# A change to a kernel

A Trainium2 kernel in Tile. Each change is traced through the code before it is run; then its result is given, and at the end why.

## The inputs

From the reference program:

~~~python
D_MODEL = 1024
BATCH = 1
SEQ = 256
DEPTH = 2
CHUNK = 64
N_MEM = 256
ROPE_THETA = 10000.0
LN_EPS = 1e-5
POOL_GROUPS = 4
POOL_GROUP_DIM = 128
POOL_WINDOWS = (2, 4, 8, 16)
POOL_WIDTH = POOL_GROUPS * POOL_GROUP_DIM
ATT_HEADS = 8
ATT_HEAD_DIM = 64
ATT_WIDTH = ATT_HEADS * ATT_HEAD_DIM
IDX_HEADS = 8
IDX_HEAD_DIM = 64
TOPK_MAX = 256
Q_BLOCK = 128
MEM_HEADS = 4
MEM_HEAD_DIM = 128
MEM_WIDTH = MEM_HEADS * MEM_HEAD_DIM
N_BRANCH = 3
BRANCH_WIDTH = 512
IN_WIDTHS = (POOL_WIDTH, ATT_WIDTH, ATT_WIDTH, ATT_WIDTH, IDX_HEADS * IDX_HEAD_DIM,
             IDX_HEAD_DIM, IDX_HEADS, MEM_WIDTH, N_BRANCH * D_MODEL)
D_IN = sum(IN_WIDTHS)
N_EXPERTS = 16
N_GROUPS = 4
EXPERTS_PER_GROUP = N_EXPERTS // N_GROUPS
TOP_K_EXPERTS = 2
GROUP_SCORE_TOPK = 2
D_EXPERT = 512
MOE_BLOCK = 128
DN_ALPHA = (2 * DEPTH) ** 0.25
DN_BETA = (8 * DEPTH) ** -0.25
kernel_name = 'hybrid_pool_dsa_mem_moe_deepnorm'
_drawn_inputs = setup_inputs
def setup_inputs(seed: int = 0) -> dict:
    key = jax.random.key(seed)
    ks = jax.random.split(key, 20)
    f32 = jnp.float32
    nrm = lambda k, shape, scale: jax.random.normal(k, shape, f32) * scale
    return {
        'x': nrm(ks[0], (BATCH, SEQ, D_MODEL), 1.0),
        'mem': nrm(ks[1], (BATCH, N_MEM, D_MODEL), 1.0),
        'positions': jnp.broadcast_to(jnp.arange(SEQ, dtype=jnp.int32)[None], (BATCH, SEQ)),
        'w_in': nrm(ks[2], (DEPTH, D_MODEL, D_IN), D_MODEL ** -0.5),
        'b_in': nrm(ks[3], (DEPTH, D_IN), 0.02),
        'pool_w': nrm(ks[4], (DEPTH, POOL_GROUPS, POOL_GROUP_DIM, POOL_GROUP_DIM), POOL_GROUP_DIM ** -0.5),
        'pool_scale': 1.0 + nrm(ks[5], (DEPTH, POOL_WIDTH), 0.02),
        'w_mem_kv': nrm(ks[6], (DEPTH, D_MODEL, 2 * MEM_WIDTH), D_MODEL ** -0.5),
        'w_br': nrm(ks[7], (DEPTH, N_BRANCH, BRANCH_WIDTH, D_MODEL), DN_BETA * BRANCH_WIDTH ** -0.5),
        'w_out': nrm(ks[8], (DEPTH, D_MODEL, D_MODEL), DN_BETA * D_MODEL ** -0.5),
        'ln1_g': 1.0 + nrm(ks[9], (DEPTH, D_MODEL), 0.02),
        'ln1_b': nrm(ks[10], (DEPTH, D_MODEL), 0.02),
        'w_router': nrm(ks[11], (D_MODEL, N_EXPERTS), D_MODEL ** -0.5),
        'router_bias': nrm(ks[12], (N_EXPERTS,), 0.01),
        'w1': nrm(ks[13], (DEPTH, N_EXPERTS, D_MODEL, D_EXPERT), D_MODEL ** -0.5),
        'w3': nrm(ks[14], (DEPTH, N_EXPERTS, D_MODEL, D_EXPERT), D_MODEL ** -0.5),
        'w2': nrm(ks[15], (DEPTH, N_EXPERTS, D_EXPERT, D_MODEL), DN_BETA * D_EXPERT ** -0.5),
        'ln2_g': 1.0 + nrm(ks[16], (DEPTH, D_MODEL), 0.02),
        'ln2_b': nrm(ks[17], (DEPTH, D_MODEL), 0.02),
    }
def setup_inputs(seed=0):
    import zlib
    import numpy as np
    out = dict(_drawn_inputs(seed))
    spreads = {}
    factors = {'b_in': 3.962, 'pool_scale': 6.046}
    for name, (base, spread) in spreads.items():
        noise = np.random.default_rng([zlib.crc32(name.encode()), seed]).standard_normal(out[name].shape)
        drawn = base * np.exp(spread * noise) if base else spread * noise
        out[name] = __import__('jax').numpy.asarray(drawn.astype(out[name].dtype))
    for name, factor in factors.items():
        out[name] = (out[name] * factor).astype(out[name].dtype)
    return out
~~~

## The kernel

This version passes the check below. Parts that the changes do not touch are left out, as marked.

~~~python
import math
from contextlib import ExitStack
import numpy as np
import concourse.bacc as _bacc
import concourse.bass as bass
import concourse.tile as tile
from concourse import mybir
from concourse.bass_utils import run_bass_kernel_spmd
F32 = mybir.dt.float32
F32R = mybir.dt.float32r
BF = mybir.dt.bfloat16
I32 = mybir.dt.int32
U32 = mybir.dt.uint32
AF = mybir.ActivationFunctionType
OP = mybir.AluOpType
AX = mybir.AxisListType
PSUM = bass.MemoryType.PSUM
D = 1024
T = 256
NL = 2
NE = 16
CAP = 64
ALPHA = float((2 * NL) ** 0.25)
EPS = 1e-5
WINDOWS = (2, 4, 8, 16)
LOOK = 2
BACK = 1.25
POLL = 2
GLIM = 2.6
VLIM = 1.0
TOL = 0.2
R9, R3, R10, R13, R14, R18, R20 = 9, 3, 14, 16, 16, 20, 23
BORD = 0, 1, 2
AFF = 0, 2
PRE = 1
ROPE = 3.0
RJ = 14, 8, 8
MKP = 24, 20, 12
MKJ = (6, 'w1'), (6, 'w3'), (7, 'w1')
KEEP = 1
HOOK = None
C_ID, C_RK, C_I4, C_SGN, C_INVF, C_N = 0, 128, 192, 196, 197, 198
P_BC, P_PS, P_LN, P_RB, P_N = 0, 90, 98, 162, 178
L_WR, L_FIX, L_ONE, L_TRI, L_N = 0, 128, 192, 320, 448
B_IQ, B_Q, B_K, B_MQ, B_U, B_G, B_IKW, NB = 0, 4, 8, 12, 16, 20, 44, 45
class Clock:
    WAIT = 0.15
    SAME = {"P": 0.0, "V": 0.12, "A": 0.12, "G": 0.12}
    def __init__(self):
        self.c = {e: 0.0 for e in "PVAG"}
        self.w, self.r, self.banks, self.psum = {}, {}, {}, set()
    @staticmethod
    def _key(a):
        ap = a.ap
        lo = a.offset % ap[0][0]
        return a.tensor.name, lo, lo + sum((c - 1) * st for st, c in ap[1:]) + 1
    @staticmethod
    def _size(a):
        n = 1
        for _, c in a.ap[1:]:
            n *= c
        return n
    def when(self, a, e):
        n, lo, hi = self._key(a)
        return max([t + (self.WAIT if by != e else self.SAME[e]) for l, h, t, by in self.w.get(n, ()) if l < hi and lo < h], default=0.0)
    def now(self, e):
        return max(self.c[e], self.c["P"])
    def alloc(self, tag, bufs, t):
        b = self.banks.setdefault(tag, [None] * bufs)
        old = b[-bufs]
        n = t.tensor.name
        b.append(n)
        self.psum.add(n)
        self.w[n] = [(0, 1 << 20, self.r.get(old, 0.0), "")]
        return t
    def bank(self, tag, k):
        b = self.banks.get(tag)
        if b is None:
            return 0.0
        bufs = {"pj": 2, "at": 4, "tr": 2}[tag]
        return max(self.r.get(b[len(b) - bufs + i], 0.0) for i in range(k))
# ... lines 82 to 98 left out
    def add(self, e, outs, ins, kind):
        t = self.c[e]
        for a in ins + outs:
            t = max(t, self.when(a, e))
        t += self.cost(e, outs, ins, kind)
        self.c[e] = t
        for a in ins:
            n = a.tensor.name
            self.r[n] = max(self.r.get(n, 0.0), t)
        for a in outs:
            n, lo, hi = self._key(a)
            self.w[n] = [x for x in self.w.get(n, ()) if not (lo <= x[0] and x[1] <= hi)] + [(lo, hi, t, e)]
class Engine:
    def __init__(self, eng, key, clock):
        self.eng, self.key, self.clock = eng, key, clock
    def __getattr__(self, kind):
        f = getattr(self.eng, kind)
        def call(*args, **kw):
            aps = [a for a in args if hasattr(a, "tensor")]
            outs = [kw[k] for k in ("out", "accum_out") if k in kw]
            if "out" not in kw:
                outs.insert(0, aps.pop(0))
            ins = aps + [v for k, v in kw.items() if k not in ("out", "accum_out") and hasattr(v, "tensor")]
            self.clock.add(self.key, outs, ins, kind)
            r = f(*args, **kw)
            if HOOK is not None:
                HOOK(r, self.key, self.clock.c[self.key], outs[0].tensor.name)
            return r
        return call
def body(tc, out, xT, xtok, memT, pos, cst, par, lay, pw, vb, lnr, wi, wik, wm, wb, wo, w1, w3, w2):
# ... lines 129 to 131 left out
    V, S, G, PE = (Engine(e, k, clk) for e, k in ((nc.vector, "V"), (nc.scalar, "A"), (nc.gpsimd, "G"), (nc.tensor, "P")))
    ctx.enter_context(tc.manual_schedule())
    cp = ctx.enter_context(tc.tile_pool(name="cp", bufs=1))
    slots = ctx.enter_context(tc.tile_pool(name="slots", bufs=1))
    sm = ctx.enter_context(tc.tile_pool(name="sm", bufs=2))
    ps = ctx.enter_context(tc.tile_pool(name="ps", bufs=2, space=PSUM))
    def pj(name):
        return clk.alloc("pj", 2, ps.tile([128, 512], F32, name=name, tag="pj", bufs=2))
    def at(name):
        return clk.alloc("at", 4, ps.tile([128, 512], F32, name=name, tag="at", bufs=4))
    def tr(name):
        return clk.alloc("tr", 2, ps.tile([128, 512], F32, name=name, tag="tr", bufs=2))
    NH = 27
    fl_ = [f"H{i}" for i in range(NH)]
    held = {}
    stream = []
    live = {}
    nxt = [0]
    limit = [0]
    def take(name, shape, dt=F32):
        assert fl_, (name, sorted(held))
        h = fl_.pop(0)
        held[name] = h
        return slots.tile(shape, dt, name=name, tag=h)
    def again(slot, name, shape, dt=F32):
        return slots.tile(shape, dt, name=name, tag=held[slot])
    def pump():
        while nxt[0] < len(stream) and fl_ and len(live) < limit[0]:
            key, shape, src = stream[nxt[0]]
            t = take("ck_" + "_".join(map(str, key)), shape)
            if key == (NL - 1, "w2", NE // 2 - 1, 3):
                for n in range(2):
                    nc.sync.dma_start(t[:, 4 * n:4 * n + 4], src[:, 4 * n:4 * n + 4])
            else:
                nc.sync.dma_start(t, src)
            live[key] = t
            nxt[0] += 1
    def free(*names):
        for n in names:
            fl_.append(held.pop(n))
        pump()
    def ring(n):
        limit[0] = n
        pump()
    def get(*key):
        return live[key]
    def done(*key):
        live.pop(key)
        free("ck_" + "_".join(map(str, key)))
    def done_as(name, *key):
        live.pop(key)
        held[name] = held.pop("ck_" + "_".join(map(str, key)))
    def plan(l):
        def add(key, src, c):
            stream.append(((l,) + key, [128, src.shape[-1] // c, c], src.rearrange("p (k c) -> p k c", c=c)))
# ... lines 187 to 189 left out
        for nm in order:
# ... lines 191 to 213 left out
    C = cp.tile([128, C_N], F32, name="C")
    P = cp.tile([128, P_N], F32, name="P")
    ident = C[:, C_ID:C_ID + 128]
    tri = cp.tile([128, 128], BF, name="tri")
    ones = cp.tile([128, 128], BF, name="ones")
    half = cp.tile([128, 2], F32, name="half")
    gs8 = cp.tile([128, 2, 8], F32, name="gs8")
    Z = {}
    def bc1(a, n):
        return a.rearrange("p (o k) -> p o k", o=1).broadcast_to([128, n, a.shape[-1]])
    def bcl(a, n):
        return a.rearrange("p (k o) -> p k o", o=1).broadcast_to([128, a.shape[-1], n])
    def bias(l, b):
        return P[:, P_BC + l * NB + b:P_BC + l * NB + b + 1]
    def ln_col(l, w, k):
        o = P_LN + (l * 4 + w) * 8 + k
        return P[:, o:o + 1]
    queue = []
    chains = []
    flags = {}
    def run_chains(force=False):
        moved = True
        while moved:
# ... lines 237 to 249 left out
    def chain(g):
        chains.append([g, None])
    def flag(*names):
        return False, lambda: all(n in flags for n in names)
    def rdy(*aps, bank=None, n=1, e="P"):
        return True, lambda: (all(clk.when(a, e) <= clk.now(e) + (e != "P") * TOL for a in aps)
                              and (bank is None or clk.bank(bank, n) + clk.WAIT <= clk.now(e)))
    deferred = []
    def run_deferred():
        while deferred:
            deferred.pop(0)()
    def unit(view, a, b, fn):
        queue.append((first.pop() if first else split(view, a, b), fn))
        run_deferred()
        if len(queue) > LOOK:
            step()
    def step():
        (h, lo), fn = queue.pop(0)
        fn(h, lo)
        run_chains()
    def flush():
        while queue:
            run_deferred()
            step()
        run_deferred()
    def settle(upto=None):
        while chains and upto not in flags:
            n = len(chains), clk.c["P"]
            run_chains()
            if (len(chains), clk.c["P"]) == n:
                k = [c[1] for c in chains]
                run_chains(True)
                if k == [c[1] for c in chains]:
                    assert queue
                    flush()
    def split_x(raw, nm):
        hi = take(nm + "_h", [128, 8, 256], F32R)
        lo = take(nm + "_l", [128, 8, 256], F32R)
        for q in range(4):
            qs = slice(2 * q, 2 * q + 2)
            S.copy(hi[:, qs], raw[:, qs])
            V.tensor_tensor(lo[:, qs], raw[:, qs], hi[:, qs].bitcast(F32), op=OP.subtract)
        return hi, lo
    nsplit = [0]
    nmm = [0]
    def split(view, a, b, e=None):
        t = again(f"sp{nsplit[0] % 3}", "wsp", [128, 2, 1024], F32R)
        hi = t[:, 0, 0:a * b].rearrange("p (a b) -> p a b", b=b)
        lo = t[:, 1, 0:a * b].rearrange("p (a b) -> p a b", b=b)
        S.copy(hi, view)
        nsplit[0] += 1
        fast = clk.c["G"] + 2.3 < clk.c["P"] + GLIM and clk.c["V"] > clk.c["P"] + VLIM
        (e or (G if fast else V)).tensor_tensor(lo, view, hi.bitcast(F32), op=OP.subtract)
        return hi, lo
    def mm3(p, ah, al, bh, bl, first, last):
        PE.matmul(p, ah, bh, start=first, stop=False)
        PE.matmul(p, ah, bl, start=False, stop=False)
        PE.matmul(p, al, bh, start=False, stop=last)
        nmm[0] += 1
        if not last and nmm[0] % POLL == 0:
            run_chains()
    class Late:
        def __getitem__(self, i):
            while "x" not in flags:
                n = len(chains), clk.c["P"]
                run_chains()
                if "x" not in flags and (len(chains), clk.c["P"]) == n:
                    run_chains(True)
            return X["x"][i]
    def unit_cm(l, nm, i, c, x, evac, m=128, last=False):
        ck = get(l, nm, i)
        def fn(h, lo):
            p = pj(nm)[0:m, 0:256]
            for k in range(8):
                mm3(p, h[:, k], lo[:, k], x[0][:, k], x[1][:, k], k == 0, k == 7)
            evac(p)
        unit(ck[:, :, c * m:(c + 1) * m], 8, m, fn)
        if last:
            done(l, nm, i)
    def units_cm4(l, nm, x, evac, which=(0, 1)):
        for i in which:
            for c in range(2):
                def ev(p, b=2 * i + c):
                    evac(b, p)
                    if b == 3:
                        flags[nm] = 1
                unit_cm(l, nm, i, c, x, ev, last=c == 1)
    def units_tm(l, nm, x, evac):
        for hf in range(2):
            ck = get(l, nm, hf)
            box = []
            for u in range(2):
                def fn(h, lo, u=u, hf=hf, box=box):
                    if u == 0:
                        box.extend((at if hf else pj)(nm) for _ in range(2))
                    for i in range(2):
                        for kk in range(4):
                            k = 4 * u + kk
                            xs = slice(i * 128, (i + 1) * 128)
                            mm3(box[i][:, 0:256], x[0][:, k, xs], x[1][:, k, xs], h[:, kk], lo[:, kk], k == 0, k == 7)
                    if u == 1:
                        for i in range(2):
# ... lines 352 to 356 left out
    def swaps(s, t):
        for a, b in ((0, 32), (32, 0), (64, 96), (96, 64)):
            if a < 64:
                S.copy(s[a:a + 32], t[b:b + 32])
            else:
                V.tensor_copy(s[a:a + 32], t[b:b + 32])
                yield
    def rotate(t, s, nb):
        G.tensor_tensor(s, s, bc1(Z["sin"], nb), op=OP.mult)
        V.tensor_tensor(t, t, bc1(Z["cos"], nb), op=OP.mult)
        yield rdy(s, e="V")
        V.tensor_tensor(t, t, s, op=OP.add)
    def rstd_of(mv, meanwhile=None):
        ve = sm.tile([128, 2], F32, name="ve", tag="ve")
        y = sm.tile([128, 2], F32, name="yn", tag="yn")
        z = sm.tile([128, 2], F32, name="zn", tag="zn")
        V.tensor_scalar(ve, mv[:, :, 1], EPS, None, op0=OP.add)
        G.tensor_tensor(y, ve, half[:, 0:2], op=OP.pow)
        V.tensor_scalar(ve, mv[:, :, 1], EPS, -0.5, op0=OP.add, op1=OP.mult)
        if meanwhile is not None:
            meanwhile()
        V.tensor_tensor(z, y, y, op=OP.mult)
        V.tensor_tensor(z, z, ve, op=OP.mult)
        V.scalar_tensor_tensor(y, z, 1.5, y, op0=OP.add, op1=OP.mult)
        return y
    def load_gb(l, w, gb):
        o = (l * 4 + w) * D
        nc.sync.dma_start(gb, bass.AP(tensor=lnr.tensor, offset=lnr.offset + o, ap=[[0, 128], [D, 2], [1, D]]))
        return gb
    def row_pairs(nm, lhs, rhs, i):
        K = 128 * (i + 1)
        done_ = {}
        def box(h):
            if h % 4 == 0:
                for d in range(2):
                    done_[h + d] = at(nm).rearrange("p (a k) -> p a k", k=256)
                for hh in range(h, h + 4):
                    r = slice((hh % 2) * 64, (hh % 2) * 64 + 64)
                    PE.matmul(done_[h + hh % 2][:, (hh - h) // 2, 0:K], lhs[r, hh // 2, i * 128:(i + 1) * 128], rhs(r, hh),
                              start=True, stop=True)
            return done_[h]
        return box
    def spread(l, w, hf, bank):
        p = bank("ln")
        for kk in range(4):
            PE.transpose(p[:, kk * 128:(kk + 1) * 128], ln_col(l, w, 4 * hf + kk).broadcast_to([128, 128]), ident)
        return p
    def warm(n):
        p = at("warm")
        for i in range(n):
            PE.matmul(p.rearrange("p (a b) -> p a b", b=128)[:, 0:2], ones, bc1(ones, 2), start=True, stop=True)
# ... lines 408 to 422 left out
        for _ in range(3):
# ... lines 424 to 446 left out
    def begin_layer(l):
        if l:
            for i in range(3):
                held[f"sp{i}"] = fl_.pop(0)
        return {"mkv": take("mkv", [128, 2, 4, 256])}
    def begin_aux():
        for a in ("aux", "aux2", "aux3"):
            Z[a] = take(a, [128, 2048])
    xt = take("xt", [128, 2, D])
# ... lines 456 to 459 left out
    for hf in range(2):
# ... lines 461 to 463 left out
    live[key] = ck
# ... lines 465 to 474 left out
    rc = cp.tile([128, 2], F32, name="rc")
# ... lines 476 to 487 left out
    for hf in range(2):
# ... lines 489 to 495 left out
    X = {"x": x0}
# ... lines 497 to 511 left out
            V.tensor_copy(tri, Z["aux2"][:, 1536 + L_TRI:1536 + L_TRI + 128])
            flags["tri"] = 1
    def mk_units(l, mem, mkv, which=(0, 1)):
        units_cm4(l, "mk", mem, lambda c, p: S.copy(mkv[:, 0, c], p), which)
    for l in range(NL):
        E, ahead = ahead, {}
        def mem_units():
            mem = E["mem"]
            mkv = E["mkv"]
            if l == 0:
                mk_units(l, mem, mkv)
            mvv = mkv[:, 1].rearrange("p (i a) t -> p i (a t)", i=2)
            units_tm(l, "mv", mem, lambda i, hf, p: S.copy(mvv[:, i, hf * 256:(hf + 1) * 256], p))
# ... lines 525 to 536 left out
        aux, aux2, aux3 = Z["aux"], Z["aux2"], Z["aux3"]
# ... lines 538 to 544 left out
        iw = sm.tile([128, 2, 8], F32, name="iw", tag="iw", bufs=1)
        bmask = [aux[:, 512 + 256 * i:768 + 256 * i] for i in range(2)]
        def c_index():
# ... lines 548 to 566 left out
            for i in range(2):
                K = 128 * (i + 1)
# ... lines 569 to 588 left out
                for r in range(8):
                    m8 = sm.tile([128, 8], F32, name="m8", tag="m8")
# ... lines 591 to 609 left out
        def c_att():
# ... lines 611 to 613 left out
            for i in range(2):
                K = 128 * (i + 1)
                nk = i + 1
                mx = sm.tile([128, 8], F32, name="mx", tag="mx")
                nm = sm.tile([128, 8], F32, name="nm", tag="nm")
                su = sm.tile([128, 8], F32, name="su", tag="su")
# ... lines 620 to 669 left out
        def c_mem():
# ... lines 671 to 679 left out
            for i in range(2):
                ts_ = slice(i * 128, (i + 1) * 128)
                mx = sm.tile([128, 4], F32, name="mmx", tag="mmx")
                nm = sm.tile([128, 4], F32, name="mnm", tag="mnm")
                su = sm.tile([128, 4], F32, name="msu", tag="msu")
# ... lines 685 to 757 left out
        wrg = aux2[:, 1536:1664].rearrange("p (k e) -> p k e", e=16)
        wc = sm.tile([128, 32], F32, name="wc", tag="wc", bufs=1)
# ... lines 760 to 776 left out
        def ev_bias(t, b0):
            return lambda c, p: S.activation(t[:, c], p, AF.Identity, bias=bias(l, b0 + c))
        units_cm4(l, "iq", x, ev_bias(iq, B_IQ))
        def ev(p):
            S.activation(ikw, p, AF.Identity, bias=bias(l, B_IKW)[0:72])
            flags["ikw"] = 1
# ... lines 783 to 803 left out
        def gate(n, c):
            return gt[n][:, c]
# ... lines 806 to 826 left out
                    def ev(p, n=n, c=2 * cp_ + c):
                        raw = "att" not in flags or "memo" not in flags
                        S.activation(gate(n, c), p, AF.Identity if raw else AF.Sigmoid, bias=bias(l, B_G + 8 * n + c))
                        if raw:
                            raws.append(8 * n + c)
# ... lines 832 to 836 left out
        for at_, n in enumerate(BORD):
            for u in range(4):
                ck = get(l, "wb", 2 * at_ + u // 2)
                def fb(h, lo, at_=at_, n=n, u=u):
# ... lines 841 to 843 left out
                    if at_ == 2 and u % 2 == 0:
                        mg.append(take(f"mg_{u // 2}", [128, 2, 4, 256], F32R))
                        ring(R14)
                    p = (pj if u % 2 else tr)("wb").rearrange("p (a t) -> p a t", t=256)
                    for a in range(2):
                        for k in range(4):
# ... lines 850 to 856 left out
                    if at_ == 2:
                        V.tensor_tensor(m, m, t, op=OP.add)
                        def fin():
                            ms = slice(2 * (u % 2), 2 * (u % 2) + 2)
                            h, lo = mg[u // 2][:, 0, ms], mg[u // 2][:, 1, ms]
                            S.copy(h, m)
                            V.tensor_tensor(lo, m, h.bitcast(F32), op=OP.subtract)
                        deferred.append(fin)
                    if u == 3 and at_ < 2:
                        free(names[n], *[f"g{n}"] * (at_ == 1))
                unit(ck[:, :, 256 * (u % 2):256 * (u % 2) + 256], 4, 256, fb)
                if u % 2:
                    done(l, "wb", 2 * at_ + u // 2)
        st = sm.tile([128, 2, 4, 6], F32, name="st", tag="st", bufs=1)
        po = {}
        lg = []
        def router(g):
            def go():
                nT = aux2[:, 512 * (g % 3):512 * (g % 3) + 512].rearrange("p (k t) -> p k t", t=256)
                if g < 3:
                    yield rdy(xt[:, :, g * 256:(g + 1) * 256], bank="tr")
                p = tr("xtr")
                for i in range(2):
                    for kk in range(2):
                        k = 2 * g + kk
                        PE.transpose(p[:, kk * 256 + i * 128:kk * 256 + (i + 1) * 128],
                                     xt[:, i, k * 128:(k + 1) * 128], ident)
                if g < 3:
                    yield rdy(p, e="A")
                S.copy(nT.rearrange("p k t -> p (k t)"), p)
                if g < 3:
                    yield rdy(nT)
                if not lg:
                    lg.extend(pj("rt")[:, 0:16] for _ in range(2))
                for k in (2 * g, 2 * g + 1):
                    for i in range(2):
                        PE.matmul(lg[i], nT[:, k - 2 * g, i * 128:(i + 1) * 128], wrg[:, k], start=k == 0, stop=k == 7)
            return go()
        for g, kq in ((0, 0), (1, 0), (0, 1), (1, 1), (2, 0), (2, 1), (3, 0), (3, 1)):
            ck = get(l, "wo", g)
            def fo(h, lo, g=g, kq=kq):
                if (g, kq) == (0, 0):
                    run_deferred()
                    free(names[BORD[2]], f"g{BORD[0]}", f"g{BORD[2]}")
                    ring(R18)
                if kq == 0:
                    po[g] = [at("wo") for _ in range(2)]
                for i in range(2):
                    p = po[g][i][:, 0:256]
                    for kk in range(4):
                        k = 4 * kq + kk
                        ts_ = slice(i * 128, (i + 1) * 128)
                        mm3(p, mg[kq][:, 0, kk, ts_], mg[kq][:, 1, kk, ts_], h[:, kk], lo[:, kk], k == 0, k == 7)
                    if kq == 1:
                        xs = xt[:, i, g * 256:(g + 1) * 256]
                        V.scalar_tensor_tensor(xs, xs, ALPHA, p, op0=OP.mult, op1=OP.add)
                        V.bn_stats(st[:, i, g], xs)
                if kq == 1 and g < 3:
                    chain(router(g))
            unit(ck[:, 4 * kq:4 * kq + 4], 4, 256, fo)
            if kq == 1:
                done(l, "wo", g)
        flush()
        settle()
        free("sp0", "sp1", "sp2", "mg_0", "mg_1")
        ring(R20)
        list(router(3))
        held["xg"] = held.pop("aux2")
        mv = sm.tile([128, 2, 2], F32, name="mvar", tag="mvar")
        for i in range(2):
            V.bn_aggr(mv[:, i], st[:, i])
        nm = sm.tile([128, 2], F32, name="nmean", tag="mnm")
        nb = sm.tile([128, 2], F32, name="nb", tag="msu")
        lt = sm.tile([128, 2, 16], F32, name="lt", tag="r_a", bufs=1)
        def centred():
            V.tensor_scalar(nm, mv[:, :, 0], -1.0, None, op0=OP.mult)
            for i in range(2):
                V.scalar_tensor_tensor(lt[:, i], wc[:, 0:16], nm[:, i:i + 1], lg[i], op0=OP.mult, op1=OP.add)
        y = rstd_of(mv, centred)
        nh = [take("nh_h", [128, 2, D], F32R), take("nh_l", [128, 2, D], F32R)]
        warm(27)
        def rt(shape, name, dt=F32, tag=None):
            return sm.tile(shape, dt, name=name, tag=tag or "r_" + name, bufs=1)
        sco = rt([128, 2, 16], "sco", tag="wc")
        for i in range(2):
            V.scalar_tensor_tensor(lt[:, i], lt[:, i], y[:, i:i + 1], wc[:, 16:32], op0=OP.mult, op1=OP.add)
        V.tensor_tensor(nb, nm, y, op=OP.mult)
        S.activation(sco, lt, AF.Sigmoid)
        for i, h in ((0, 0), (1, 0), (0, 1), (1, 1)):
            cs = slice(h * 512, (h + 1) * 512)
            for dst in (nh[0], xt) if h == 0 else (nh[0],):
                S.activation(dst[:, i, cs], xt[:, i, cs], AF.Identity, bias=nb[:, i:i + 1], scale=y[:, i:i + 1])
            if h == 0:
                G.tensor_tensor(nh[1][:, i, cs], xt[:, i, cs], nh[0][:, i, cs].bitcast(F32), op=OP.subtract)
        bi = rt([128, 2, 16], "bi", tag="r_a")
        V.tensor_tensor(bi, sco, bc1(P[:, P_RB:P_RB + 16], 2), op=OP.add)
# ... lines 953 to 959 left out
        t1 = sm.tile([128, 8], F32, name="t1", tag="m8")
        t2 = sm.tile([128, 8], F32, name="t2", tag="mx")
# ... lines 962 to 970 left out
        ne = sm.tile([128, 2, 4], F32, name="ne", tag="su")
# ... lines 972 to 982 left out
        V.tensor_scalar(mb, val, float(np.float32(2.0e38)), None, op0=OP.is_equal)
# ... lines 984 to 993 left out
        gsl = sm.tile([128, 8], F32, name="gsl", tag="nm")
# ... lines 995 to 998 left out
        PT, PQ = {}, {}
        ppt = [sm.tile([128, 2, 256], F32R, name="Pq", tag="pq", bufs=1)]
        def slot():
            ppt.append(ppt.pop(0))
            return ppt[-1]
        def onehot(qd):
            Pq = PQ[qd] = slot()
            for i in range(2):
                V.tensor_tensor(Pq[:, i].rearrange("p (e r) -> p e r", r=64), bc1(C[:, C_RK:C_RK + 64], 4),
                                bcl(rkm[:, i, 4 * qd:4 * qd + 4], 64), op=OP.is_equal)
        def gather(qd, banks, c0=0, c1=8):
            Pq = PQ[qd]
            for c in range(c0, c1):
                o = banks[c % 2]("gx")[:, 0:256]
                for i in range(2):
                    for hl in range(2):
                        PE.matmul(o, nh[hl][:, i, c * 128:(c + 1) * 128], Pq[:, i],
                                  start=i == 0 and hl == 0, stop=i == 1 and hl == 1)
                if (c < 4 if qd == 0 else c % 2 == 0):
                    S.activation(xg[:, c], o, AF.Identity, bias=ln_col(l, 1, c), scale=ln_col(l, 0, c))
                else:
                    V.tensor_scalar(xg[:, c], o, ln_col(l, 0, c), ln_col(l, 1, c), op0=OP.mult, op1=OP.add)
        def gates_moe():
            tmp = sco
            V.tensor_tensor(tmp, mb, sco, op=OP.mult)
            ws = sm.tile([128, 2], F32, name="ws", tag="zn")
# ... lines 1025 to 1031 left out
            cm = sm.tile([128, 1], F32, name="cm", tag="ve")
            V.tensor_reduce(cm, rkv[:, 2], axis=AX.X, op=OP.max)
            V.tensor_scalar(fl, cm[0:1], float(CAP), None, op0=OP.is_gt)
        def slot_gates(qd):
            Pq = PQ[qd]
            p = pj("gs")
            for jj in range(2):
                for i in range(2):
                    PE.matmul(p[:, jj * 32:(jj + 1) * 32], Pq[:, i, jj * 128:(jj + 1) * 128],
                              Gs[0][:, i].rearrange("p h e -> p (h e)"), start=i == 0, stop=i == 1)
            for jj in range(2):
                j = 2 * qd + jj
                for a in range(2):
                    r, o = slice(64 * a, 64 * a + 64), jj * 32 + 2 * j + a
                    V.tensor_reduce(gsl[r, j:j + 1], p[r, o:o + 17:16], axis=AX.X, op=OP.add)
        def placement(qd):
            Pq = PQ.pop(qd)
            p = tr("pt")
            for jj in range(2):
                for i in range(2):
                    PE.transpose(p[:, jj * 256 + i * 128:jj * 256 + (i + 1) * 128],
                                 Pq[:, i, jj * 128:(jj + 1) * 128].bitcast(F32), ident)
            t = slot()
            V.tensor_copy(t, p.rearrange("p (j t) -> p j t", t=256))
            PT[qd] = t
        def overflow(acc):
            v_ = nc.values_load(fl[0:1, 0:1], min_val=0, max_val=1)
            with tc.If(v_ > 0):
# ... lines 1060 to 1068 left out
                for e in range(NE):
                    for f in range(4):
# ... lines 1071 to 1098 left out
                        for i in range(2):
                            for hf in range(2):
                                PE.matmul(acc[i][hf], ht[:, i * 128:(i + 1) * 128], w2t[:, hf * 512:(hf + 1) * 512],
                                          start=False, stop=False)
        acc = []
        def combine(j, yt, hf):
            if not acc:
                acc.extend([at("acc"), at("acc")] for _ in range(2))
            for i in range(2):
                for hl in range(2):
                    PE.matmul(acc[i][hf], PT[j // 2][:, j % 2, i * 128:(i + 1) * 128], yt[:, hl],
                              start=j == 0 and hl == 0, stop=j == NE // 2 - 2 and hl == 1)
                if j == NE // 2 - 2:
                    xs = xt[:, i, hf * 512:hf * 512 + 512]
                    V.scalar_tensor_tensor(xs, xs, ALPHA, acc[i][hf], op0=OP.mult, op1=OP.add)
        def combine_last(yt, a, b):
            for i in range(2):
                p = at("cb")[:, 0:b - a]
                sel = PT[3][:, 1, i * 128:(i + 1) * 128]
                if yt.dtype == F32:
                    PE.matmul(p, sel.bitcast(F32), yt[:, 0, a:b], start=True, stop=True)
                else:
                    for hl in range(2):
                        PE.matmul(p, sel, yt[:, hl, a:b], start=hl == 0, stop=hl == 1)
                V.tensor_tensor(xt[:, i, a:b], xt[:, i, a:b], p, op=OP.add)
        def scaled(j, yt, p, a, b):
            S.activation(yt[:, 0, a:b], p, AF.Copy, scale=gsl[:, j:j + 1])
            if yt.dtype == F32R:
                V.scalar_tensor_tensor(yt[:, 1, a:b], p, gsl[:, j:j + 1], yt[:, 0, a:b].bitcast(F32),
                                       op0=OP.mult, op1=OP.subtract)
        def stats(a, b):
            for q in range(a // 256, b // 256):
                for i in range(2):
                    V.bn_stats(st2[:, i, q], xt[:, i, q * 256:q * 256 + 256])
        def early_mem(j, nm):
            if l + 1 == NL:
# ... lines 1135 to 1153 left out
        for j in range(NE // 2):
            qd, jj = j // 2, j % 2
            if j == NE // 2 - 1:
                st2 = sm.tile([128, 2, 4, 6], F32, name="st2", tag="st", bufs=1)
# ... lines 1158 to 1163 left out
            def affine(hf, w):
                p = spread(l, w, hf, pj)
                for i in range(2):
                    xs = xt[:, i, hf * 512:hf * 512 + 512]
                    V.tensor_tensor(xs, xs, p, op=(OP.mult, OP.add)[w])
# ... lines 1169 to 1204 left out
            def rest():
                if jj == 0 and j:
                    slot_gates(qd)
                    placement(qd)
                if 0 < j and jj == 0 and qd < 3:
                    onehot(qd + 1)
                if jj == 1 and qd < 3:
                    gather(qd + 1, (tr, pj))
            if early:
                rest()
# ... lines 1215 to 1221 left out
            if j == 0:
                slot_gates(0)
            p = tr("ht")
            for f in range(4):
                PE.transpose(p[:, f * 128:(f + 1) * 128], sil[:, f * 128:(f + 1) * 128], ident)
            S.copy(hid[:, 0:256], p[:, 0:256])
            V.tensor_copy(hid[:, 256:512], p[:, 256:512])
            if not early:
                rest()
            hT = hid.rearrange("p (f s) -> p f s", s=128)
            if j == NE // 2 - 1:
                y7 = take("yt7", [128, 2, D], F32 if tail else F32R)
            if j == 0:
                ring(NH if l + 1 == NL else NH - 5)
            if j < NE // 2 - 1:
                yp = [pj("y"), pj("y")]
                for f in range(4):
                    for hf in range(2):
# ... lines 1240 to 1242 left out
                    if j == 0 and f == 3:
                        done_as("yt", l, "w2", j, f)
                        yt = again("yt", "yt", [128, 4, 512], F32R)
                        ppt.extend(yt[:, i].rearrange("p (i t) -> p i t", t=256) for i in (2, 3))
                        ppt.append(ppt.pop(0))
                    elif j == NE // 2 - 3 and f == 3:
                        done_as("xt", l, "w2", j, f)
                    else:
                        done(l, "w2", j, f)
                scaled(j, yt, yp[0], 0, 512)
                if j == 0:
                    placement(0)
                    onehot(1)
                prev = (j, yp[1])
                if j == NE // 2 - 2:
                    overflow(acc)
                    ring(NH if l + 1 == NL else RJ[2])
                    if l + 1 == NL:
                        held["gb"] = held.pop("nh_h")
                    else:
                        free("nh_h")
# ... lines 1264 to 1267 left out
                continue
            pieces = [(0, 512), (512, 768)] + ([(768, 896), (896, 1024)] if tail else [(768, 1024)])
            for n, (lo_, hi_) in enumerate(pieces):
                p = (tr if n >= 2 else pj)("y")[:, 0:hi_ - lo_]
                for f in range(4):
                    q = f // 2 if n == 0 else min(n, 2) + 1
                    for a in range(2):
                        w = get(l, "w2", j, q)
                        if n == 0:
                            w = w[:, 4 * a + 2 * (f % 2):4 * a + 2 * (f % 2) + 2].rearrange("p k c -> p (k c)")
                        elif hi_ - lo_ == 128:
                            w = w[:, 4 * (n - 2) + 2 * a + f // 2, 128 * (f % 2):128 * (f % 2) + 128]
                        else:
                            w = w[:, 4 * a + f]
                        PE.matmul(p[a * 64:(a + 1) * 64], hT[:, f, a * 64:(a + 1) * 64], w, start=f == 0, stop=f == 3)
                    if f % 2 == 1 and n == 0 or f == 3 and n and hi_ % 256 == 0:
                        done(l, "w2", j, q)
                scaled(j, y7, p, lo_, hi_)
                if n == 1:
                    combine_last(y7, 0, 512)
                    stats(0, 512)
                if n == 2 and tail:
                    combine_last(y7, 512, 768)
                    stats(512, 768)
        free("hs")
        if l + 1 == NL:
            free("yt")
        mv2 = sm.tile([128, 2, 2], F32, name="mvar2", tag="mvar")
        nb2 = sm.tile([128, 2], F32, name="nb2", tag="msu")
        def finish_stats():
            for i in range(2):
                V.bn_aggr(mv2[:, i], st2[:, i])
            y2 = rstd_of(mv2)
            V.scalar_tensor_tensor(nb2, mv2[:, :, 0], -1.0, y2, op0=OP.mult, op1=OP.mult)
            return y2
        if l + 1 < NL:
            def next_x(l=l, y7=y7):
                for q in (2, 3):
                    yield rdy(y7[:, 1, q * 256:q * 256 + 256], bank="at", n=2)
                    combine_last(y7, q * 256, q * 256 + 256)
                    stats(q * 256, q * 256 + 256)
                free("yt7", "yt")
                y2 = finish_stats()
                yield rdy(y2)
                V.tensor_scalar(xt[:, 0], xt[:, 0], mv2[:, 0, 0:1], y2[:, 0:1], op0=OP.subtract, op1=OP.mult)
                S.activation(xt[:, 1], xt[:, 1], AF.Identity, bias=nb2[:, 1:2], scale=y2[:, 1:2])
                xr = take("xraw", [128, 8, 256])
                hi = take("x_h", [128, 8, 256], F32R)
                lo = take("x_l", [128, 8, 256], F32R)
                def parts(k):
                    qs = slice(k - 1, k + 1)
                    S.copy(hi[:, qs], xr[:, qs])
                    V.tensor_tensor(lo[:, qs], xr[:, qs], hi[:, qs].bitcast(F32), op=OP.subtract)
                for k2 in range(4):
                    yield rdy(xt, bank="at")
                    p = at("xtr").rearrange("p (k t) -> p k t", t=256)
                    for kk in range(2):
                        for i in range(2):
                            k = 2 * k2 + kk
                            PE.transpose(p[:, kk, i * 128:(i + 1) * 128], xt[:, i, k * 128:(k + 1) * 128], ident)
                    k = 2 * k2
                    S.activation(xr[:, k], p[:, 0], AF.Identity, bias=ln_col(l, 3, k), scale=ln_col(l, 2, k))
                    V.tensor_scalar(xr[:, k + 1], p[:, 1], ln_col(l, 2, k + 1), ln_col(l, 3, k + 1), op0=OP.mult, op1=OP.add)
                    if k2:
                        parts(2 * k2 - 1)
                parts(7)
                X["x"] = (hi, lo)
                free("xraw")
                flags["x"] = 1
                gb = load_gb(l, 2, take("gb", [128, 2, D]))
                for i in range(2):
                    for o, op in ((0, OP.mult), (1, OP.add)):
                        yield True, lambda t=clk.c["P"] + 9.0: clk.c["P"] >= t
                        G.tensor_tensor(xt[:, i], xt[:, i], gb[:, o], op=op)
                free("gb")
            chain(next_x())
        else:
            for a in (768, 896):
                combine_last(y7, a, a + 128)
            stats(768, 1024)
            y2 = finish_stats()
            def block(i, hf):
                return xt[:, i, hf * 512:hf * 512 + 512], gb[:, 0, hf * 512:hf * 512 + 512], gb[:, 1, hf * 512:hf * 512 + 512]
            def store(i, hf):
                nc.sync.dma_start(out[0, i * 128:(i + 1) * 128, hf * 512:(hf + 1) * 512], block(i, hf)[0])
            for i, hf in ((1, 0), (0, 1), (1, 1)):
                xs = block(i, hf)[0]
                S.activation(xs, xs, AF.Identity, bias=nb2[:, i:i + 1], scale=y2[:, i:i + 1])
            for i, hf, e in ((0, 0, None), (1, 0, G), (0, 1, V), (1, 1, V)):
                xs, g_, b_ = block(i, hf)
                if e is None:
                    V.scalar_tensor_tensor(xs, xs, mv2[:, i, 0:1], g_, op0=OP.subtract, op1=OP.mult)
                    V.scalar_tensor_tensor(xs, xs, y2[:, i:i + 1], b_, op0=OP.mult, op1=OP.add)
                else:
                    e.tensor_tensor(xs, xs, g_, op=OP.mult)
                    e.tensor_tensor(xs, xs, b_, op=OP.add)
            for i, hf in ((0, 0), (0, 1), (1, 0), (1, 1)):
                store(i, hf)
    ctx.close()
def constants():
    c = np.zeros((128, C_N), np.float32)
    p = np.arange(128)
    c[:, C_ID:C_ID + 128] = np.eye(128)
    c[:, C_RK:C_RK + 64] = np.arange(64) - 1024
    c[:, C_I4:C_I4 + 4] = np.arange(4)
    c[:, C_SGN] = np.where(p % 64 < 32, -1.0, 1.0)
    inv = (10000.0 ** (-np.arange(32) / 32.0)).astype(np.float32)
    c[:, C_INVF] = inv[p % 32]
    return c
def layer_constants(w_router):
    c = np.zeros((128, L_N), np.float32)
    p = np.arange(128)
    c[:, L_WR:L_WR + 128] = kmajor(w_router)
    t = np.arange(16)
    for g, w in enumerate(WINDOWS):
        c[:, L_FIX + 16 * g:L_FIX + 16 * g + 16] = (np.float32(w) / np.minimum(t + 1, w).astype(np.float32))
    c[:, L_ONE:L_ONE + 128] = 1.0
    c[:, L_TRI:L_TRI + 128] = p[:, None] < p[None, :]
    return c
def kmajor(w):
    return np.ascontiguousarray(w.reshape(-1, 128, w.shape[-1]).transpose(1, 0, 2)).reshape(128, -1)
def kernel(x, mem, positions, w_in, b_in, pool_w, pool_scale, w_mem_kv, w_br, w_out, ln1_g, ln1_b,
           w_router, router_bias, w1, w3, w2, ln2_g, ln2_b):
    A = lambda a: np.asarray(a)
# ... lines 1392 to 1430 left out
    last = arr["w2"][:, -1]
# ... lines 1432 to 1435 left out
    aps = {n: nc.dram_tensor(n, a.shape, mybir.dt.from_np(a.dtype), kind="ExternalInput").ap() for n, a in arr.items()}
    o = nc.dram_tensor("out_0_dram", (1, T, D), F32, kind="ExternalOutput").ap()
# ... lines 1438 to 1442 left out
~~~

## The check

Each version is built for the chip and then run in the instruction-level simulator with its race detector on. The run must end, and the outputs must be finite and agree with the reference within bounds. A version can fail by a data race, a semaphore race, a deadlock, NaN or inf, wrong values, a read of memory that it has not written, or a refusal by the build. The simulator fills memory that was never written with NaN and refuses most reads of bytes that still belong to an earlier tile. Tile gives a tile its slot at its first write; tiles of one tag take their slots in the order in which the code first writes them, while other ready work may be reordered; a deadlock over slots is found when the kernel is built.

## Change 1, to the kernel above

~~~diff
--- before.py
+++ after.py
@@ -38,6 +38,7 @@
 MKP = 24, 20, 12
 MKJ = (6, 'w1'), (6, 'w3'), (7, 'w1')
 KEEP = 1
+EARLY = 2
 HOOK = None
 C_ID, C_RK, C_I4, C_SGN, C_INVF, C_N = 0, 128, 192, 196, 197, 198
 P_BC, P_PS, P_LN, P_RB, P_N = 0, 90, 98, 162, 178
@@ -366,17 +367,23 @@
         V.tensor_tensor(t, t, bc1(Z["cos"], nb), op=OP.mult)
         yield rdy(s, e="V")
         V.tensor_tensor(t, t, s, op=OP.add)
-    def rstd_of(mv, meanwhile=None):
+    def rstd_of(mv, meanwhile=()):
+        meanwhile = list(meanwhile)
+        def spare():
+            if meanwhile:
+                meanwhile.pop(0)()
         ve = sm.tile([128, 2], F32, name="ve", tag="ve")
         y = sm.tile([128, 2], F32, name="yn", tag="yn")
         z = sm.tile([128, 2], F32, name="zn", tag="zn")
         V.tensor_scalar(ve, mv[:, :, 1], EPS, None, op0=OP.add)
         G.tensor_tensor(y, ve, half[:, 0:2], op=OP.pow)
-        V.tensor_scalar(ve, mv[:, :, 1], EPS, -0.5, op0=OP.add, op1=OP.mult)
-        if meanwhile is not None:
-            meanwhile()
+        v2 = sm.tile([128, 2], F32, name="v2", tag="ve")
+        V.tensor_scalar(v2, mv[:, :, 1], EPS, -0.5, op0=OP.add, op1=OP.mult)
+        spare()
         V.tensor_tensor(z, y, y, op=OP.mult)
-        V.tensor_tensor(z, z, ve, op=OP.mult)
+        spare()
+        V.tensor_tensor(z, z, v2, op=OP.mult)
+        spare()
         V.scalar_tensor_tensor(y, z, 1.5, y, op0=OP.add, op1=OP.mult)
         return y
     def load_gb(l, w, gb):
@@ -868,8 +875,20 @@
                 if u % 2:
                     done(l, "wb", 2 * at_ + u // 2)
         st = sm.tile([128, 2, 4, 6], F32, name="st", tag="st", bufs=1)
+        mv = sm.tile([128, 2, 2], F32, name="mvar", tag="mvar")
         po = {}
         lg = []
+        last = {}
+        def router_last(i):
+            nT = aux2[:, 0:512].rearrange("p (k t) -> p k t", t=256)
+            p = tr("xtr")
+            for kk in range(2):
+                PE.transpose(p[:, kk * 128:kk * 128 + 128], xt[:, i, (6 + kk) * 128:(7 + kk) * 128], ident)
+            S.copy(nT[:, :, i * 128:(i + 1) * 128], p[:, 0:256].rearrange("p (k t) -> p k t", t=128))
+            def go():
+                for k in (6, 7):
+                    PE.matmul(lg[i], nT[:, k - 6, i * 128:(i + 1) * 128], wrg[:, k], start=False, stop=k == 7)
+            return go
         def router(g):
             def go():
                 nT = aux2[:, 512 * (g % 3):512 * (g % 3) + 512].rearrange("p (k t) -> p k t", t=256)
@@ -907,10 +926,15 @@
                         k = 4 * kq + kk
                         ts_ = slice(i * 128, (i + 1) * 128)
                         mm3(p, mg[kq][:, 0, kk, ts_], mg[kq][:, 1, kk, ts_], h[:, kk], lo[:, kk], k == 0, k == 7)
+                        if (g, kq, i, kk) == (3, 1, 1, EARLY):
+                            settle()
+                            last[0] = router_last(0)
                     if kq == 1:
                         xs = xt[:, i, g * 256:(g + 1) * 256]
                         V.scalar_tensor_tensor(xs, xs, ALPHA, p, op0=OP.mult, op1=OP.add)
                         V.bn_stats(st[:, i, g], xs)
+                        if g == 3:
+                            V.bn_aggr(mv[:, i], st[:, i])
                 if kq == 1 and g < 3:
                     chain(router(g))
             unit(ck[:, 4 * kq:4 * kq + 4], 4, 256, fo)
@@ -920,19 +944,15 @@
         settle()
         free("sp0", "sp1", "sp2", "mg_0", "mg_1")
         ring(R20)
-        list(router(3))
+        last[0]()
+        router_last(1)()
         held["xg"] = held.pop("aux2")
-        mv = sm.tile([128, 2, 2], F32, name="mvar", tag="mvar")
-        for i in range(2):
-            V.bn_aggr(mv[:, i], st[:, i])
         nm = sm.tile([128, 2], F32, name="nmean", tag="mnm")
         nb = sm.tile([128, 2], F32, name="nb", tag="msu")
         lt = sm.tile([128, 2, 16], F32, name="lt", tag="r_a", bufs=1)
-        def centred():
-            V.tensor_scalar(nm, mv[:, :, 0], -1.0, None, op0=OP.mult)
-            for i in range(2):
-                V.scalar_tensor_tensor(lt[:, i], wc[:, 0:16], nm[:, i:i + 1], lg[i], op0=OP.mult, op1=OP.add)
-        y = rstd_of(mv, centred)
+        def centred(i):
+            return lambda: V.scalar_tensor_tensor(lt[:, i], wc[:, 0:16], nm[:, i:i + 1], lg[i], op0=OP.mult, op1=OP.add)
+        y = rstd_of(mv, (lambda: V.tensor_scalar(nm, mv[:, :, 0], -1.0, None, op0=OP.mult), centred(0), centred(1)))
         nh = [take("nh_h", [128, 2, D], F32R), take("nh_l", [128, 2, D], F32R)]
         warm(27)
         def rt(shape, name, dt=F32, tag=None):
@@ -1111,12 +1131,12 @@
                 if j == NE // 2 - 2:
                     xs = xt[:, i, hf * 512:hf * 512 + 512]
                     V.scalar_tensor_tensor(xs, xs, ALPHA, acc[i][hf], op0=OP.mult, op1=OP.add)
-        def combine_last(yt, a, b):
+        def combine_last(yt, a, b, off=0):
             for i in range(2):
                 p = at("cb")[:, 0:b - a]
                 sel = PT[3][:, 1, i * 128:(i + 1) * 128]
                 if yt.dtype == F32:
-                    PE.matmul(p, sel.bitcast(F32), yt[:, 0, a:b], start=True, stop=True)
+                    PE.matmul(p, sel.bitcast(F32), yt[:, 0, a - off:b - off], start=True, stop=True)
                 else:
                     for hl in range(2):
                         PE.matmul(p, sel, yt[:, hl, a:b], start=hl == 0, stop=hl == 1)
@@ -1230,7 +1250,8 @@
                 rest()
             hT = hid.rearrange("p (f s) -> p f s", s=128)
             if j == NE // 2 - 1:
-                y7 = take("yt7", [128, 2, D], F32 if tail else F32R)
+                y7 = take("yt7", [128, 2, D], F32R)
+                y8 = take("yt8", [128, 1, 256]) if tail else None
             if j == 0:
                 ring(NH if l + 1 == NL else NH - 5)
             if j < NE // 2 - 1:
@@ -1282,7 +1303,10 @@
                         PE.matmul(p[a * 64:(a + 1) * 64], hT[:, f, a * 64:(a + 1) * 64], w, start=f == 0, stop=f == 3)
                     if f % 2 == 1 and n == 0 or f == 3 and n and hi_ % 256 == 0:
                         done(l, "w2", j, q)
-                scaled(j, y7, p, lo_, hi_)
+                if n < 2 or not tail:
+                    scaled(j, y7, p, lo_, hi_)
+                else:
+                    scaled(j, y8, p, lo_ - 768, hi_ - 768)
                 if n == 1:
                     combine_last(y7, 0, 512)
                     stats(0, 512)
@@ -1294,10 +1318,10 @@
             free("yt")
         mv2 = sm.tile([128, 2, 2], F32, name="mvar2", tag="mvar")
         nb2 = sm.tile([128, 2], F32, name="nb2", tag="msu")
-        def finish_stats():
+        def finish_stats(meanwhile=()):
             for i in range(2):
                 V.bn_aggr(mv2[:, i], st2[:, i])
-            y2 = rstd_of(mv2)
+            y2 = rstd_of(mv2, meanwhile)
             V.scalar_tensor_tensor(nb2, mv2[:, :, 0], -1.0, y2, op0=OP.mult, op1=OP.mult)
             return y2
         if l + 1 < NL:
@@ -1343,26 +1367,41 @@
             chain(next_x())
         else:
             for a in (768, 896):
-                combine_last(y7, a, a + 128)
+                combine_last(y8, a, a + 128, 768)
             stats(768, 1024)
-            y2 = finish_stats()
             def block(i, hf):
                 return xt[:, i, hf * 512:hf * 512 + 512], gb[:, 0, hf * 512:hf * 512 + 512], gb[:, 1, hf * 512:hf * 512 + 512]
             def store(i, hf):
                 nc.sync.dma_start(out[0, i * 128:(i + 1) * 128, hf * 512:(hf + 1) * 512], block(i, hf)[0])
-            for i, hf in ((1, 0), (0, 1), (1, 1)):
+            def norm(i, hf):
                 xs = block(i, hf)[0]
                 S.activation(xs, xs, AF.Identity, bias=nb2[:, i:i + 1], scale=y2[:, i:i + 1])
-            for i, hf, e in ((0, 0, None), (1, 0, G), (0, 1, V), (1, 1, V)):
-                xs, g_, b_ = block(i, hf)
-                if e is None:
-                    V.scalar_tensor_tensor(xs, xs, mv2[:, i, 0:1], g_, op0=OP.subtract, op1=OP.mult)
-                    V.scalar_tensor_tensor(xs, xs, y2[:, i:i + 1], b_, op0=OP.mult, op1=OP.add)
-                else:
-                    e.tensor_tensor(xs, xs, g_, op=OP.mult)
-                    e.tensor_tensor(xs, xs, b_, op=OP.add)
-            for i, hf in ((0, 0), (0, 1), (1, 0), (1, 1)):
-                store(i, hf)
+            def gain(e, i, hf):
+                xs, g_, _ = block(i, hf)
+                e.tensor_tensor(xs, xs, g_, op=OP.mult)
+            def shift(e, i, hf):
+                xs, _, b_ = block(i, hf)
+                e.tensor_tensor(xs, xs, b_, op=OP.add)
+            def centre(i, hf):
+                xs, g_, _ = block(i, hf)
+                V.scalar_tensor_tensor(xs, xs, mv2[:, i, 0:1], g_, op0=OP.subtract, op1=OP.mult)
+            y2 = finish_stats((lambda: centre(0, 0),))
+            def scale(i, hf):
+                xs, _, b_ = block(i, hf)
+                V.scalar_tensor_tensor(xs, xs, y2[:, i:i + 1], b_, op0=OP.mult, op1=OP.add)
+            norm(1, 0)
+            norm(1, 1)
+            gain(G, 1, 0)
+            shift(G, 1, 0)
+            scale(0, 0)
+            store(0, 0)
+            centre(0, 1)
+            scale(0, 1)
+            store(0, 1)
+            gain(V, 1, 1)
+            shift(V, 1, 1)
+            store(1, 0)
+            store(1, 1)
     ctx.close()
 def constants():
     c = np.zeros((128, C_N), np.float32)
~~~

### Trace

1. Diff in order.
   - `EARLY = 2`: a constant.
   - `rstd_of`: takes a sequence of callables, adds tile `v2` on tag "ve" and three `spare()` points.
   - Layer body: `mv` (tag "mvar") is declared earlier. `last` and `router_last(i)` are new, using tag "tr", `aux2[:, 0:512]` and `lg[i]`.
   - `fo`: at (3,1,1,2) it calls `settle()` and `router_last(0)`. `bn_aggr` moves in.
   - After `settle()`: `last[0]()` and `router_last(1)()` replace `list(router(3))`, and `centred` is split.
   - `combine_last` gains `off`. `y7` becomes F32R in both layers, and `y8` [128,1,256] F32 takes a slot.
   - `finish_stats` passes `meanwhile`. The tail is reordered into norm/gain/shift/centre/scale.

2. `rstd_of`. Could `v2` overwrite `ve` while GpSimd reads it for `pow`? Tag "ve" sits in `sm` with bufs=2, so `ve` takes one slot and `v2` the other. The slot `v2` takes was last held by an earlier `v2` or by `cm`, whose readers (`z*v2`, the `is_gt` into `fl`) are issued earlier. The next user waits for those releases, and none needs a later instruction. `v2` is written before `V.tensor_tensor(z, z, v2)`. Closed.

3. Spare order at the first call:
   - spare 1 writes `nm` as -mean.
   - `z=y*y`.
   - spare 2 is `centred(0)`, reading `nm[:,0:1]`, `wc` and `lg[0]`.
   - `z*v2`.
   - spare 3 is `centred(1)`.

   `nm` precedes both readers, and `lt` is complete before the later `lt*y`. Each STT has one PSUM tensor input, `lg[i]`, so the one-PSUM-input limit holds. Three callables meet three spares, so none is dropped. The default `()` leaves every spare empty for `next_x`.

4. Statistics. `V.bn_aggr(mv[:, i], st[:, i])` runs only with kq == 1 and g == 3, right after `bn_stats` wrote `st[:, i, 3]`. Groups 0, 1 and 2 were written by (0,1), (1,1) and (2,1), which are earlier queue entries. Both i are aggregated before `rstd_of`. "mvar" alternates two slots over mv, mv2, mv, mv2; the layer-1 `mv` takes the slot of the layer-0 `mv`, long read. `next_x` can still read the layer-0 `mv2` in the other slot.

5. Place of the early router. For unit (3,1), i=0 does k=4..7, then writes `xt[:,0,768:1024]` and its stats. With i=1, after kk=0,1,2 (k=4,5,6) the hook fires. `router_last(0)` transposes `xt[:,0,768:896]` and `[896:1024]`, both already written. The i=1 accumulation in `po[3][1]` is still open. Does an inserted transpose clear its bits? The Trainium skill's PSUM page says a start clears bits over one bank only. The transposes go to a "tr" tile and the router matmuls to "pj" tiles, while `po[3]` is in "at". Separate tiles hold separate banks, so k=7 still adds properly.

6. Could `settle()` inside `fo` reach `assert queue`? This is the last unit, so the queue is empty after the pop. The old `settle()` also ran after `flush()` with an empty queue, so a chain that could not be forced then would assert there too. The only printed setter between hook and old place is none: no flag is set by kk=3 or the i=1 evacuation. The routers yield only `rdy` conditions, marked True and forceable in settling. The body of `run_chains` is partly left out, but `mm3` already calls it from inside `fn`, so such nesting is in use.

7. Slot cycle: could a forced chain want a bank whose release lies after the hook? Routers 0..2 take "tr" and, once, two "pj" banks for `lg`. Older "pj" tiles were evacuated by units already run; `fo` takes no "pj". Each "tr" tile is released by its `S.copy`, emitted before the next matmul. The "at" tiles of `po[3]` are not asked for by a router. A pool, attention or memory chain would use others, but the wb units read their results before wo begins. Closed on what is printed.

8. `lg` sums. After `settle()`, routers 0..2 have issued k=0..5 for both i, k=0 with start=True. Then `last[0]()` adds k=6,7 to `lg[0]` and `router_last(1)()` adds k=6,7 to `lg[1]`, both start=False. Eight terms each, in separate banks. `router_last(0)` fills `nT[:, :, 0:128]` and `router_last(1)` fills 128:256. The source `p[:, 0:256]` viewed as k=2, t=128 matches transposes at 0 and 128. `aux2[:,0:512]` was router 0's buffer, whose readers are already issued and tracked; `wrg` starts at 1536.

9. `y7`/`y8`. In the tail, pieces 0 and 1 write both halves of `y7[...,0:768]`. `combine_last(y7,0,512)` and `(512,768)` take the F32R branch and read exactly that. Pieces 2 and 3 write `y8[:,0,0:128]` and `[128:256]`. The reads with off=768 are 0:128 and 128:256, into `xt` 768:896 and 896:1024. The F32 branch bitcasts `sel`, so both operands are F32. Every column is combined once. Line `tail` is left out, but the old last branch combined only 768 on, so tail must hold in the last layer.

10. Does the second `take` find a slot? NH is 27. At j=7 the w1 and w3 chunks of that pair have been consumed, and `ring(NH)` leaves only four w2 chunks and a handful of named tiles (xt, hs, yt, gb). The stream ends with w2 of j=7, so freed slots are not taken again. `y8` needs 1 KiB of an 8 KiB slot. The exact list is partly in left-out lines, but the margin is wide. Its first write waits on readers issued earlier.

11. Final order. `centre(0,0)` runs inside `rstd_of` after `bn_aggr` wrote `mv2` and after all stats read `xt`. `y2` is bound before `norm` and `scale` are called. Blocks:
    - (0,0) and (0,1) get centre then scale.
    - (1,0) gets norm, G gain and shift.
    - (1,1) gets norm, V gain and shift.

    Algebra: ((x-m)g)r+b each way. All four are stored after their last write, and the GpSimd operands are SBUF. The removed norm of (0,1) is replaced by its centre, so nothing is normalised twice.

12. Weighing: no fault was found. The riskiest access is the transpose of `xt[:,0,768:1024]` within the open i=1 group; it closes by the preceding `V.scalar_tensor_tensor(xs, xs, ALPHA, p, ...)` for i=0 and by the separate "tr" bank. What remains is the left-out part of `run_chains` and the slot count. The forecast is a pass.

Verdict before the run: it passes the check (chance of passing: 90 in 100).

### Result

The version passed the check.

## Why change 1 passed

A near version deadlocked:

~~~text
DeadlockException: Deadlock detected!
Tile xtr_3016 (needed by I-3017, InstMatmult from kernel.py::124) is waiting for a slot of tag 'pj' of pool 'ps' (bufs=2); all of that tag's slots are held by rt_2904, rt_2905.
Tile ck_0_w2_1_1_3031 (needed by I-3032, InstDMACopy from kernel.py::167) is waiting for a slot of tag 'H5' of pool 'slots' (bufs=1); all of that tag's slots are held by wsp_2926.
If the tiles on a line above must be live at the same time, raise bufs= for their tag or give some of them another tag.
  line 1457, in kernel: with tile.TileContext(nc) as tc:
~~~

From that version to this one (the hunks that bear on the fault; 6 others are left out):

~~~diff
--- before.py
+++ after.py
@@ -39,5 +39,5 @@
 MKJ = (6, 'w1'), (6, 'w3'), (7, 'w1')
 KEEP = 1
-EARLY = 1
+EARLY = 2
 HOOK = None
 C_ID, C_RK, C_I4, C_SGN, C_INVF, C_N = 0, 128, 192, 196, 197, 198
@@ -881,5 +882,5 @@
         def router_last(i):
             nT = aux2[:, 0:512].rearrange("p (k t) -> p k t", t=256)
-            p = tr("xtr") if i else pj("xtr")
+            p = tr("xtr")
             for kk in range(2):
                 PE.transpose(p[:, kk * 128:kk * 128 + 128], xt[:, i, (6 + kk) * 128:(7 + kk) * 128], ident)
~~~

The version could most easily have broken at the bank taken by `router_last(0)`, which now runs inside `fo` while the router sums are open. `lg.extend(pj("rt")[:, 0:16] for _ in range(2))` takes both slots of tag 'pj', and both are read last by `centred(0)` and `centred(1)`, which are issued only after `last[0]()` and `router_last(1)()`.

The near version wrote `p = tr("xtr") if i else pj("xtr")`. For i=0 the transpose tile asked for a third 'pj' slot. The last matmuls into `lg[0]` need this transpose's copy, and those into `lg[1]` are issued behind it on the same engine, so neither held slot can be released first. The message names the wait: xtr_3016 waits for tag 'pj' (bufs=2), all held by rt_2904 and rt_2905.

The line `p = tr("xtr")` keeps it right: tag "tr" has two banks of its own, and each router tile there is released by its `S.copy`. The second line of the message, ck_0_w2_1_1_3031 behind wsp_2926, is likely a consequence: that weight split is read by matmuls standing behind the blocked transpose. The rule, that a slot frees only after its tile's last access, comes from Tile's behaviour and the message. The other printed difference, `EARLY`, does not change which tag is used; 6 hunks are not printed. The effect of `EARLY = 1` alone was not run.

On a chip. No chip run of this version is shown, and a pass in the simulator leaves that open.

The trace in hindsight. The forecast was right. Steps 5 and 7 decided it: `lg` holds two "pj" banks and the early transpose goes to "tr". Step 7 closed the slot question for routers 0 to 2; the transpose's own bank was placed in "tr" by step 5, without saying that "pj" would have been fatal. Steps 6, 7, 9 and 10 rested partly on left-out lines: `run_chains`, the definition of `tail`, and the list of held H slots. The result settles that `settle()` inside `fo` ends, and that `yt8` finds a slot.

To carry over. When an instruction is moved earlier into a span where accumulators are open, count the slots of the tag it draws from, and check that no holder's release depends on the moved instruction itself.
